# Filler matmuls on TensorE at kernel start and before the layer-norm transposes, in a two-layer hybrid attention kernel with manual semaphores

A Trainium2 kernel in raw Bass, reviewed for correctness before it was run.

## The reference

~~~python
import math
import jax, jax.numpy as jnp
from jax import lax
import numpy as np
D_MODEL = 2048
BATCH = 1
SEQ = 256
DEPTH = 2
HEAD_DIM = 128
A_HEADS = 8
A_DK = 128
A_DV = 128
A_CHUNK = 64
B_HEADS = 8
B_KV_GROUPS = 2
B_HPG = B_HEADS // B_KV_GROUPS
CMP_LEN = 32
CMP_STRIDE = 16
SLC_LEN = 64
N_SLC = 16
WIN = 512
B_QBLK = 64
C_HEADS = 8
MOBA_BLOCK = 256
MOBA_TOPK = 3
C_QBLK = 32
D_HEADS = 4
D_DK = 128
D_DV = 2 * D_DK
D_QBLK = 128
D_FF = ((8 * D_MODEL + 3 * 256 - 1) // (3 * 256)) * 256
DEEPNORM_ALPHA = (2 * DEPTH) ** 0.25
DEEPNORM_BETA = (8 * DEPTH) ** -0.25
N_EVEN = (DEPTH + 1) // 2
N_ODD = DEPTH // 2
NEG_INF = -1e30
FORCE_SCORE = 1e9
LN_EPS = 1e-5
RMS_EPS = 1e-6
AB_SPLITS = (A_HEADS * A_DK, A_HEADS * A_DK, A_HEADS * A_DV, A_HEADS * A_DV, B_HEADS * HEAD_DIM) + (B_KV_GROUPS * HEAD_DIM,) * 6 + (3 * B_HEADS,)
AB_IN = sum(AB_SPLITS)
AB_MIX = A_HEADS * A_DV + B_HEADS * HEAD_DIM
CD_SPLITS = (C_HEADS * HEAD_DIM,) * 3 + (D_HEADS * 2 * D_DK, D_HEADS * 2 * D_DK, D_HEADS * D_DV)
CD_IN = sum(CD_SPLITS)
CD_MIX = C_HEADS * HEAD_DIM + D_HEADS * D_DV
kernel_name = 'hybrid_hgrn2_nsa_moba_diffattn_deepnorm'
def _split(z, sizes):
    offs = np.cumsum(sizes)[:-1].tolist()
    return jnp.split(z, offs, axis=-1)
def _layer_norm(x, w, b):
    xf = x.astype(jnp.float32)
    mu = xf.mean(-1, keepdims=True)
    var = jnp.square(xf - mu).mean(-1, keepdims=True)
    return ((xf - mu) * lax.rsqrt(var + LN_EPS) * w.astype(jnp.float32) + b.astype(jnp.float32)).astype(x.dtype)
def _rms_norm(x, w):
    xf = x.astype(jnp.float32)
    return xf * lax.rsqrt(jnp.mean(xf * xf, -1, keepdims=True) + RMS_EPS) * w.astype(jnp.float32)
def _masked_softmax(s, mask):
    p = jax.nn.softmax(jnp.where(mask, s.astype(jnp.float32), NEG_INF), axis=-1)
    return p * mask
def _gather_blocks(blocks, idx):
    return jax.vmap(jax.vmap(lambda bl, ix: bl[ix]))(blocks, idx)
def _swiglu(h, w_in, w_out):
    g, u = jnp.split(h @ w_in, 2, axis=-1)
    return (jax.nn.silu(g) * u) @ w_out
def _hgrn2(q, f_raw, i, g, lb, norm_w):
    bsz, t_len, _ = q.shape
    dt = q.dtype
    nc = t_len // A_CHUNK
    f = lb + (1.0 - lb) * jax.nn.sigmoid(f_raw.astype(jnp.float32))
    logf = jnp.log(f)
    k = 1.0 - f
    qf = jax.nn.silu(q.astype(jnp.float32))
    def heads(z, d):
        return z.reshape(bsz, nc, A_CHUNK, A_HEADS, d).transpose(1, 0, 3, 2, 4)
    qc, kc, lc = heads(qf, A_DK), heads(k, A_DK), heads(logf, A_DK)
    vc = heads(i.astype(jnp.float32), A_DV)
    b = jnp.cumsum(lc, axis=3)
    b_last = b[..., -1:, :]
    q_t = qc * jnp.exp(b)
    k_t = kc * jnp.exp(-b)
    causal = jnp.tril(jnp.ones((A_CHUNK, A_CHUNK), dtype=bool))
    att = jnp.where(causal, jnp.einsum('nbhcd,nbhsd->nbhcs', q_t, k_t), 0.0)
    o_intra = jnp.einsum('nbhcs,nbhsv->nbhcv', att, vc)
    u = jnp.einsum('nbhcd,nbhcv->nbhdv', kc * jnp.exp(b_last - b), vc)
    decay = jnp.exp(b_last[..., 0, :])
    def step(state, inp):
        qt, dec, uu = inp
        o = jnp.einsum('bhcd,bhdv->bhcv', qt, state)
        return dec[..., None] * state + uu, o
    s0 = jnp.zeros((bsz, A_HEADS, A_DK, A_DV), jnp.float32)
    _, o_inter = lax.scan(step, s0, (q_t, decay, u))
    o = (o_intra + o_inter).transpose(1, 0, 3, 2, 4).reshape(bsz, t_len, A_HEADS, A_DV)
    gate = jax.nn.silu(g.astype(jnp.float32)).reshape(bsz, t_len, A_HEADS, A_DV)
    o = _rms_norm(o, norm_w) * gate
    return o.reshape(bsz, t_len, A_HEADS * A_DV).astype(dt)
def _cmp_to_slc(p, nb):
    ratio = SLC_LEN // CMP_STRIDE
    n_over = CMP_LEN // CMP_STRIDE
    ax = p.ndim - 1
    right = ratio * nb - p.shape[-1]
    pp = jnp.pad(p, [(0, 0)] * ax + [(n_over - 1, right)])
    terms = []
    for m in range(ratio):
        for n in range(n_over):
            st = m - n + n_over - 1
            terms.append(lax.slice_in_dim(pp, st, st + ratio * (nb - 1) + 1, stride=ratio, axis=ax))
    return sum(terms)
def _nsa(q, k_c, v_c, k_s, v_s, k_w, v_w, gate, pos_k, w1k, w2k, pos_v, w1v, w2v):
    bsz, t_len, _ = q.shape
    dt = q.dtype
    scale = HEAD_DIM ** -0.5
    qh = q.reshape(bsz, t_len, B_KV_GROUPS, B_HPG, HEAD_DIM).transpose(0, 2, 3, 1, 4)
    def kv(z):
        return z.reshape(bsz, t_len, B_KV_GROUPS, HEAD_DIM).transpose(0, 2, 1, 3)
    n_cmp = (t_len - CMP_LEN) // CMP_STRIDE + 1
    cidx = np.arange(n_cmp)[:, None] * CMP_STRIDE + np.arange(CMP_LEN)[None, :]
    def compress(z, pos, w1, w2):
        blk = kv(z)[:, :, cidx] + pos
        hid = jax.nn.silu(blk.reshape(bsz, B_KV_GROUPS, n_cmp, CMP_LEN * HEAD_DIM) @ w1)
        return hid @ w2
    k_cmp = compress(k_c, pos_k, w1k, w2k)
    v_cmp = compress(v_c, pos_v, w1v, w2v)
    cmp_end = jnp.arange(n_cmp) * CMP_STRIDE + (CMP_LEN - 1)
    nb = t_len // SLC_LEN
    n_sel = min(N_SLC, nb)
    k_slc = kv(k_s).reshape(bsz, B_KV_GROUPS, nb, SLC_LEN, HEAD_DIM)
    v_slc = kv(v_s).reshape(bsz, B_KV_GROUPS, nb, SLC_LEN, HEAD_DIM)
    wpad = ((0, 0), (0, 0), (WIN, 0), (0, 0))
    k_win = jnp.pad(kv(k_w), wpad)
    v_win = jnp.pad(kv(v_w), wpad)
    gates = jax.nn.sigmoid(gate.astype(jnp.float32)).reshape(bsz, t_len, B_KV_GROUPS, B_HPG, 3).transpose(0, 2, 3, 1, 4)
    nqb = t_len // B_QBLK
    q_blocks = qh.reshape(bsz, B_KV_GROUPS, B_HPG, nqb, B_QBLK, HEAD_DIM).transpose(3, 0, 1, 2, 4, 5)
    g_blocks = gates.reshape(bsz, B_KV_GROUPS, B_HPG, nqb, B_QBLK, 3).transpose(3, 0, 1, 2, 4, 5)
    starts = jnp.arange(nqb, dtype=jnp.int32) * B_QBLK
    jb = jnp.arange(nb)
    lpos = jnp.arange(SLC_LEN)
    def block(args):
        qb, gb, q0 = args
        t = q0 + jnp.arange(B_QBLK)
        s = jnp.einsum('bghqd,bgnd->bghqn', qb, k_cmp) * scale
        p_c = _masked_softmax(s, cmp_end[None, :] <= t[:, None])
        o_c = jnp.einsum('bghqn,bgnd->bghqd', p_c.astype(dt), v_cmp)
        p_slc = _cmp_to_slc(p_c.sum(axis=2), nb)
        cur = t // SLC_LEN
        valid = jb[None, :] <= cur[:, None]
        forced = (jb[None, :] == 0) | (jb[None, :] == cur[:, None]) | (jb[None, :] == cur[:, None] - 1)
        score = jnp.where(valid, jnp.where(forced, FORCE_SCORE, p_slc), NEG_INF)
        _, idx = lax.top_k(score, n_sel)
        ks = _gather_blocks(k_slc, idx)
        vs = _gather_blocks(v_slc, idx)
        s = jnp.einsum('bghqd,bgqnld->bghqnl', qb, ks) * scale
        kpos = idx[..., None] * SLC_LEN + lpos
        m_s = (kpos <= t[:, None, None])[:, :, None]
        s = s.reshape(s.shape[:4] + (n_sel * SLC_LEN,))
        m_s = m_s.reshape(m_s.shape[:4] + (n_sel * SLC_LEN,))
        p_s = _masked_softmax(s, m_s)
        o_s = jnp.einsum('bghqk,bgqkd->bghqd', p_s.astype(dt), vs.reshape(vs.shape[:3] + (n_sel * SLC_LEN, HEAD_DIM)))
        kw = lax.dynamic_slice_in_dim(k_win, q0, WIN + B_QBLK, axis=2)
        vw = lax.dynamic_slice_in_dim(v_win, q0, WIN + B_QBLK, axis=2)
        wpos = q0 - WIN + jnp.arange(WIN + B_QBLK)
        m_w = (wpos[None, :] <= t[:, None]) & (wpos[None, :] > t[:, None] - WIN) & (wpos[None, :] >= 0)
        s = jnp.einsum('bghqd,bgkd->bghqk', qb, kw) * scale
        p_w = _masked_softmax(s, m_w)
        o_w = jnp.einsum('bghqk,bgkd->bghqd', p_w.astype(dt), vw)
        return (gb[..., 0:1] * o_c + gb[..., 1:2] * o_s + gb[..., 2:3] * o_w).astype(dt)
    o = lax.map(block, (q_blocks, g_blocks, starts))
    return o.transpose(1, 0, 4, 2, 3, 5).reshape(bsz, t_len, B_HEADS * HEAD_DIM)
def _moba(q, k, v):
    bsz, t_len, _ = q.shape
    dt = q.dtype
    scale = HEAD_DIM ** -0.5
    nbm = -(-t_len // MOBA_BLOCK)
    t_pad = nbm * MOBA_BLOCK
    def heads(z):
        return z.reshape(bsz, t_len, C_HEADS, HEAD_DIM).transpose(0, 2, 1, 3)
    qh = heads(q)
    pad = ((0, 0), (0, 0), (0, t_pad - t_len), (0, 0))
    kp = jnp.pad(heads(k), pad)
    vp = jnp.pad(heads(v), pad)
    k_blk = kp.reshape(bsz, C_HEADS, nbm, MOBA_BLOCK, HEAD_DIM)
    v_blk = vp.reshape(bsz, C_HEADS, nbm, MOBA_BLOCK, HEAD_DIM)
    k_mean = k_blk.astype(jnp.float32).mean(axis=3).astype(dt)
    n_top = min(MOBA_TOPK, max(nbm - 1, 1))
    nqb = t_len // C_QBLK
    q_blocks = qh.reshape(bsz, C_HEADS, nqb, C_QBLK, HEAD_DIM).transpose(2, 0, 1, 3, 4)
    starts = jnp.arange(nqb, dtype=jnp.int32) * C_QBLK
    jb = jnp.arange(nbm)
    def block(args):
        qb, q0 = args
        t = q0 + jnp.arange(C_QBLK)
        cur = q0 // MOBA_BLOCK
        gate = jnp.einsum('bhqd,bhnd->bhqn', qb, k_mean).astype(jnp.float32)
        gate = jnp.where(jb < cur, gate, NEG_INF)
        _, idx = lax.top_k(gate, n_top)
        sel_ok = idx < cur
        ks = _gather_blocks(k_blk, idx)
        vs = _gather_blocks(v_blk, idx)
        s_sel = jnp.einsum('bhqd,bhqnld->bhqnl', qb, ks).reshape(bsz, C_HEADS, C_QBLK, n_top * MOBA_BLOCK)
        m_sel = jnp.broadcast_to(sel_ok[..., None], sel_ok.shape + (MOBA_BLOCK,)).reshape(s_sel.shape)
        k_own = lax.dynamic_slice_in_dim(kp, cur * MOBA_BLOCK, MOBA_BLOCK, axis=2)
        v_own = lax.dynamic_slice_in_dim(vp, cur * MOBA_BLOCK, MOBA_BLOCK, axis=2)
        s_own = jnp.einsum('bhqd,bhkd->bhqk', qb, k_own)
        opos = cur * MOBA_BLOCK + jnp.arange(MOBA_BLOCK)
        m_own = jnp.broadcast_to(opos[None, :] <= t[:, None], s_own.shape)
        s = jnp.concatenate([s_sel, s_own], axis=-1) * scale
        m = jnp.concatenate([m_sel, m_own], axis=-1)
        p = _masked_softmax(s, m).astype(dt)
        n_sel_keys = n_top * MOBA_BLOCK
        o = jnp.einsum('bhqk,bhqkd->bhqd', p[..., :n_sel_keys], vs.reshape(bsz, C_HEADS, C_QBLK, n_sel_keys, HEAD_DIM))
        return o + jnp.einsum('bhqk,bhkd->bhqd', p[..., n_sel_keys:], v_own)
    o = lax.map(block, (q_blocks, starts))
    return o.transpose(1, 0, 3, 2, 4).reshape(bsz, t_len, C_HEADS * HEAD_DIM)
def _diff_attn(q, k, v, lq1, lk1, lq2, lk2, subln_w, layer_idx):
    bsz, t_len, _ = q.shape
    dt = q.dtype
    scale = D_DK ** -0.5
    lam_init = 0.8 - 0.6 * math.exp(-0.3 * layer_idx)
    f32 = jnp.float32
    lam = (jnp.exp(jnp.sum(lq1.astype(f32) * lk1.astype(f32))) - jnp.exp(jnp.sum(lq2.astype(f32) * lk2.astype(f32))) + lam_init)
    qh = q.reshape(bsz, t_len, D_HEADS, 2, D_DK).transpose(0, 2, 3, 1, 4)
    kh = k.reshape(bsz, t_len, D_HEADS, 2, D_DK).transpose(0, 2, 3, 1, 4)
    vh = v.reshape(bsz, t_len, D_HEADS, D_DV).transpose(0, 2, 1, 3)
    nqb = t_len // D_QBLK
    q_blocks = qh.reshape(bsz, D_HEADS, 2, nqb, D_QBLK, D_DK).transpose(3, 0, 1, 2, 4, 5)
    starts = jnp.arange(nqb, dtype=jnp.int32) * D_QBLK
    kpos = jnp.arange(t_len)
    def block(args):
        qb, q0 = args
        t = q0 + jnp.arange(D_QBLK)
        s = jnp.einsum('bhmqd,bhmkd->bhmqk', qb, kh) * scale
        p = _masked_softmax(s, kpos[None, :] <= t[:, None])
        w = p[:, :, 0] - lam * p[:, :, 1]
        return jnp.einsum('bhqk,bhkv->bhqv', w.astype(dt), vh)
    o = lax.map(block, (q_blocks, starts))
    o = o.transpose(1, 0, 3, 2, 4).reshape(bsz, t_len, D_HEADS, D_DV)
    o = _rms_norm(o, subln_w) * (1.0 - lam_init)
    return o.reshape(bsz, t_len, D_HEADS * D_DV).astype(dt)
def setup_inputs(seed: int = 0) -> dict:
    key = jax.random.key(seed)
    ks = jax.random.split(key, 22)
    def nrm(k, shape, s):
        return jax.random.normal(k, shape, jnp.float32) * s
    return {
        'x': nrm(ks[0], (BATCH, SEQ, D_MODEL), 1.0),
        'ln_w': 1.0 + nrm(ks[1], (DEPTH, 2, D_MODEL), 0.05),
        'ln_b': nrm(ks[2], (DEPTH, 2, D_MODEL), 0.02),
        'ffn_w_in': nrm(ks[3], (DEPTH, D_MODEL, 2 * D_FF), D_MODEL ** -0.5),
        'ffn_w_out': nrm(ks[4], (DEPTH, D_FF, D_MODEL), DEEPNORM_BETA * D_FF ** -0.5),
        'ab_w_in': nrm(ks[5], (N_EVEN, D_MODEL, AB_IN), D_MODEL ** -0.5),
        'ab_w_out': nrm(ks[6], (N_EVEN, AB_MIX, D_MODEL), DEEPNORM_BETA * AB_MIX ** -0.5),
        'hgrn_lower_bounds': nrm(ks[7], (DEPTH + 1, A_HEADS * A_DK), 0.1),
        'hgrn_norm_w': 1.0 + nrm(ks[8], (N_EVEN, A_DV), 0.05),
        'nsa_cmp_pos_k': nrm(ks[9], (N_EVEN, CMP_LEN, HEAD_DIM), 0.02),
        'nsa_cmp_k_w1': nrm(ks[10], (N_EVEN, CMP_LEN * HEAD_DIM, HEAD_DIM), (CMP_LEN * HEAD_DIM) ** -0.5),
        'nsa_cmp_k_w2': nrm(ks[11], (N_EVEN, HEAD_DIM, HEAD_DIM), HEAD_DIM ** -0.5),
        'nsa_cmp_pos_v': nrm(ks[12], (N_EVEN, CMP_LEN, HEAD_DIM), 0.02),
        'nsa_cmp_v_w1': nrm(ks[13], (N_EVEN, CMP_LEN * HEAD_DIM, HEAD_DIM), (CMP_LEN * HEAD_DIM) ** -0.5),
        'nsa_cmp_v_w2': nrm(ks[14], (N_EVEN, HEAD_DIM, HEAD_DIM), HEAD_DIM ** -0.5),
        'cd_w_in': nrm(ks[15], (N_ODD, D_MODEL, CD_IN), D_MODEL ** -0.5),
        'cd_w_out': nrm(ks[16], (N_ODD, CD_MIX, D_MODEL), DEEPNORM_BETA * CD_MIX ** -0.5),
        'diff_lambda_q1': nrm(ks[17], (N_ODD, D_DK), 0.1),
        'diff_lambda_k1': nrm(ks[18], (N_ODD, D_DK), 0.1),
        'diff_lambda_q2': nrm(ks[19], (N_ODD, D_DK), 0.1),
        'diff_lambda_k2': nrm(ks[20], (N_ODD, D_DK), 0.1),
        'diff_subln_w': 1.0 + nrm(ks[21], (N_ODD, D_DV), 0.05),
    }
def reference(x, ln_w, ln_b, ffn_w_in, ffn_w_out, ab_w_in, ab_w_out, hgrn_lower_bounds, hgrn_norm_w,
              nsa_cmp_pos_k, nsa_cmp_k_w1, nsa_cmp_k_w2, nsa_cmp_pos_v, nsa_cmp_v_w1, nsa_cmp_v_w2,
              cd_w_in, cd_w_out, diff_lambda_q1, diff_lambda_k1, diff_lambda_q2, diff_lambda_k2, diff_subln_w):
    lb_all = jnp.cumsum(jax.nn.softmax(hgrn_lower_bounds.astype(jnp.float32), axis=0), axis=0)
    h = x
    for layer in range(DEPTH):
        if layer % 2 == 0:
            e = layer // 2
            (a_q, a_f, a_i, a_g, b_q, b_kc, b_vc, b_ks, b_vs, b_kw, b_vw, b_g) = _split(h @ ab_w_in[e], AB_SPLITS)
            o_a = _hgrn2(a_q, a_f, a_i, a_g, lb_all[layer], hgrn_norm_w[e])
            o_b = _nsa(b_q, b_kc, b_vc, b_ks, b_vs, b_kw, b_vw, b_g,
                       nsa_cmp_pos_k[e], nsa_cmp_k_w1[e], nsa_cmp_k_w2[e],
                       nsa_cmp_pos_v[e], nsa_cmp_v_w1[e], nsa_cmp_v_w2[e])
            mix = jnp.concatenate([o_a, o_b], axis=-1) @ ab_w_out[e]
        else:
            o_idx = layer // 2
            (c_q, c_k, c_v, d_q, d_k, d_v) = _split(h @ cd_w_in[o_idx], CD_SPLITS)
            o_c = _moba(c_q, c_k, c_v)
            o_d = _diff_attn(d_q, d_k, d_v, diff_lambda_q1[o_idx], diff_lambda_k1[o_idx],
                             diff_lambda_q2[o_idx], diff_lambda_k2[o_idx], diff_subln_w[o_idx], layer)
            mix = jnp.concatenate([o_c, o_d], axis=-1) @ cd_w_out[o_idx]
        h = _layer_norm(DEEPNORM_ALPHA * h + mix, ln_w[layer, 0], ln_b[layer, 0])
        h = _layer_norm(DEEPNORM_ALPHA * h + _swiglu(h, ffn_w_in[layer], ffn_w_out[layer]), ln_w[layer, 1], ln_b[layer, 1])
    return h
_drawn_inputs = setup_inputs
def setup_inputs(seed=0):
    import zlib
    import numpy as np
    out = dict(_drawn_inputs(seed))
    spreads = {}
    factors = {'hgrn_lower_bounds': 8.0,
     'hgrn_norm_w': 6.78,
     'nsa_cmp_pos_k': 36.512,
     'nsa_cmp_k_w1': 3.668,
     'nsa_cmp_k_w2': 3.89,
     'nsa_cmp_pos_v': 8.0,
     'diff_lambda_q1': 18.928,
     'diff_lambda_k1': 3.625,
     'diff_lambda_q2': 3.594,
     'diff_lambda_k2': 5.524,
     'diff_subln_w': 7.208}
    for name, (base, spread) in spreads.items():
        noise = np.random.default_rng([zlib.crc32(name.encode()), seed]).standard_normal(out[name].shape)
        drawn = base * np.exp(spread * noise) if base else spread * noise
        out[name] = __import__('jax').numpy.asarray(drawn.astype(out[name].dtype))
    for name, factor in factors.items():
        out[name] = (out[name] * factor).astype(out[name].dtype)
    return out
~~~

## The kernel before

This version passed the check below.

Parts that the change does not touch are left out, as marked.

~~~python
import math
from contextlib import ExitStack
import concourse.bass as bass
from concourse import mybir
F32 = mybir.dt.float32
F32R = mybir.dt.float32r
BF16 = mybir.dt.bfloat16
U32 = mybir.dt.uint32
ACT = mybir.ActivationFunctionType
ALU = mybir.AluOpType
AX = mybir.AxisListType
P = 128
T = 256
NT = T // P
D = 2048
KT = D // P
FF = 5632
HD = 128
CK = 2
CW = 512
UC = KT // CK
RAW_RING = 4
SPLIT_RING = 4
LOAD = 16 * CK
LEAD = SPLIT_RING - 1
NB = D // CW
CMP_LEN, CMP_STRIDE = 32, 16
NCMP = (T - CMP_LEN) // CMP_STRIDE + 1
HPG = 4
HCHUNK = 64
NHC = T // HCHUNK
ALPHA = 4 ** 0.25
SCALE = HD ** -0.5
NEG = -1e30
LN_EPS, RMS_EPS = 1e-5, 1e-6
LAM_INIT = 0.8 - 0.6 * math.exp(-0.3)
LN_EXP_SET = 6
SILU_SET = 18
EXP_CAP = 1.5e19
FFN_STEPS = FF // (2 * T)
FFN_CHUNKS = 2 * UC + 2 * NB
OUT_ORDER = [(0, 0), (1, 0), (0, 1), (1, 1), (2, 0), (2, 1), (3, 0), (3, 1)]
FFN_BANKS = [(4, 5), (6, 7), (0, 1), (2, 3)]
FFN_ACC = NB * (FFN_STEPS + 1)
AB_NSA = 4096
AB_KC, AB_KS, AB_GATE = AB_NSA + 1024, AB_NSA + 1536, AB_NSA + 2560
NGATE = 24
OUT_STREAM = ([(0, j) for j in range(UC - 1)] + [(1, j) for j in range(5)] + [(0, UC - 1)]
              + [(1, j) for j in range(5, UC)] + [(cb, j) for cb in range(2, NB) for j in range(UC)])
OUT0_END = OUT_STREAM.index((0, UC - 1)) + 1 - UC
UNITS0 = ["cmp", "keys", "values", "q0", "q1"] + [f"h{h}" for h in range(8)] + ["out"] * NB
UNITS1 = ["mv0", "mp0", "mp1", "mv1", "mp2", "mp3", "dv0", "dp0", "dp1", "dv1", "dp2", "dp3"] + ["out"] * NB
WORK1 = {2: ("moba", 0), 3: ("moba", 1), 5: ("moba", 2), 6: ("moba", 3),
         8: ("diff", 0), 9: ("diff", 1), 11: ("diff", 2), 12: ("diff", 3)}
FFN0 = len(UNITS0) * UC
L1 = FFN0 + FFN_CHUNKS * FFN_STEPS
FFN1 = L1 + len(UNITS1) * UC
N_IN0 = len(UNITS0) - NB
N_MAPS0 = 16
N_PLAIN0 = 8
N_NORM0 = 8
C_LB, C_NORM, C_SUB, C_LAM, C_POS, C_END = 0, 24, 25, 27, 31, 95
def nsa_head(u):
    return u - 5 if 5 <= u < 13 else None
def hgrn_head(u):
    return u - 6 if 6 <= u < 14 else None
def out_ktile(layer, j):
    k = CK * j
    return (k + 8) % KT if layer == 0 else k
def acc_act_count(layer, u):
    return layer * N_IN0 + u + 1
def acc_dve_count(layer, u):
    return layer * len(UNITS0) + u + 1
def tile_done_count(part):
    return part // 2 * (FFN_STEPS + 1) + (1 if part % 2 == 0 else FFN_STEPS + 1)
def build(nc, x, ln_w, ln_b, ffn_w_in, ffn_w_out, ab_w_in, ab_w_out, hgrn_lower_bounds, hgrn_norm_w,
          nsa_cmp_pos_k, nsa_cmp_k_w1, nsa_cmp_k_w2, nsa_cmp_pos_v, nsa_cmp_v_w1, nsa_cmp_v_w2,
          cd_w_in, cd_w_out, diff_lambda_q1, diff_lambda_k1, diff_lambda_q2, diff_lambda_k2,
          diff_subln_w, out):
    with ExitStack() as ctx:
        def sb(name, shape, dt=F32):
            return ctx.enter_context(nc.sbuf_tensor(name, shape, dt))
        def sem(name):
            return ctx.enter_context(nc.semaphore(name))
        res = sb("res", [P, NT, D])
        wb = sb("wb", [P, 2, D])
        w1 = wb[:].rearrange("p a (l j) -> p (a l) j", j=HD)
        xh = sb("xh", [P, KT, T], F32R)
        xl = sb("xl", [P, KT, T], F32R)
        oh = sb("oh", [P, KT, T], F32R)
        ol = sb("ol", [P, KT, T], F32R)
        fh, fl = oh[:, 0:4, :], ol[:, 0:4, :]
        raw = [sb(f"raw{i}", [P, CK, CW]) for i in range(RAW_RING)]
        wh = [sb(f"wh{i}", [P, CK, CW], F32R) for i in range(SPLIT_RING)]
        wl = [sb(f"wl{i}", [P, CK, CW], F32R) for i in range(SPLIT_RING)]
        scratch = sb("scratch", [P, 3, CK * T])
        xfull = [scratch[:, i, :].rearrange("p (k t) -> p k t", k=CK) for i in range(3)]
        blk = scratch[:].rearrange("p a b -> p (a b)")[:, 0:CMP_LEN * 2 * NCMP].rearrange(
            "p (l g n) -> p l g n", l=CMP_LEN, g=2)
        ident = sb("ident", [P, P])
        identb = sb("identb", [P, P], BF16)
        negmask = sb("negmask", [P, P], BF16)
        means = sb("means", [P, P])
        rows1 = sb("rows1", [P, P])
        rows2 = sb("rows2", [P, P])
        cols1 = sb("cols1", [P, P])
        cols2 = sb("cols2", [P, P])
        stats = sb("stats", [P, NT, NB, 6])
        mv = sb("mv", [P, NT, 2])
        lnvar = sb("lnvar", [P, NT])
        rstd = sb("rstd", [P, NT])
        shift = sb("shift", [P, 1])
        eps_ln = sb("eps_ln", [P, 1])
        eps_rms = sb("eps_rms", [P, 1])
        one = sb("one", [P, 1])
        kT = sb("kT", [P, 4, T])
        vnat = sb("vnat", [P, NT, CW])
        qT = sb("qT", [P, 8, T])
        mx = sb("mx", [P, 2])
        negmx = sb("negmx", [P, 2])
        rowsum = sb("rowsum", [P, 2, 2])
        fac = sb("fac", [P, 2, 2])
        prob = [sb(f"prob{i}", [P, 3 * P]) for i in range(2)]
        pT = sb("pT", [P, 3 * P])
        of = sb("of", [P, 2, T])
        sq = sb("sq", [P, 2, T])
        rootb = sq
        lam = sb("lam", [P, 8])
        cT = sb("cT", [P, 4, T])
        fs = cT[:, 0:2, :]
        ff = cT[:, 2:4, :]
        gw = sq[:].rearrange("p a t -> p (a t)")[:, 0:KT * NGATE].rearrange("p (k n) -> p k n", k=KT)
        gwh = sb("gwh", [P, KT, NGATE], F32R)
        gwl = sb("gwl", [P, KT, NGATE], F32R)
        gateT = of[0:NGATE, 0, :]
        gates = sb("gates", [P, NT, NGATE])
        hid = sb("hid", [P, 2 * NCMP])
        w2 = sb("w2", [P, 2, HD])
        kcmp = sb("kcmp", [P, 2 * NCMP])
        vcmp = sb("vcmp", [NCMP, 2, HD])
        cmask = sb("cmask", [P, NT * HPG, NCMP])
        cneg = sb("cneg", [P, NT * HPG, NCMP])
        pc = [sb(f"pc{g}", [P, NT * HPG, NCMP]) for g in range(2)]
        cmx = sb("cmx", [P, NT * HPG])
        csum = sb("csum", [P, NT * HPG])
        pcT = sb("pcT", [NCMP, T])
        lbc = sb("lbc", [P, 2, 8])
        lbt = sb("lbt", [P, 3, 8])
        lbm = sb("lbm", [P, 2, 8])
        omask = sb("omask", [P, NT, P], U32)
        reset = sb("reset", [P, T])
        hx = sb("hx", [P, 3, T])
        hv = sb("hv", [P, NT, HD])
        hg = sb("hg", [P, T])
        hk = sb("hk", [P, T])
        hb = sb("hb", [P, T])
        hs = sb("hs", [P, T])
        he = sb("he", [P, T])
        hn = sb("hn", [P, 2, T])
        hdec = sb("hdec", [P, NHC])
# ... lines 161 to 163 left out
        bank = [ctx.enter_context(nc.psum_tensor(f"bank{i}", [P, CW], F32)) for i in range(8)]
        scores_ps, pT_ps, o_ps, misc_ps = bank[4], bank[5], bank[6], bank[7]
        def pair(ap):
            return ap[:].rearrange("p (a t) -> p a t", a=2)
        def acc_banks(u):
            return (bank[0], bank[1]) if u % 2 == 0 else (bank[2], bank[3])
        def row_cols(i):
            return pT_ps[:, i * P:(i + 1) * P]
# ... lines 172 to 177 left out
        acc_act = sem("acc_act")
        acc_dve = sem("acc_dve")
        x_loaded = [sem(f"x_loaded{q}") for q in range(NB)]
        rows_loaded = sem("rows_loaded")
# ... lines 182 to 204 left out
        ffn_hl = sem("ffn_hl")
        ffn_acc = sem("ffn_acc")
        s_scores = sem("s_scores")
        s_negmx = sem("s_negmx")
# ... lines 209 to 281 left out
        def _(sp):
# ... lines 283 to 310 left out
            def mixers(layer, units, c0):
                for u, kind in enumerate(units):
                    for k in range(UC):
                        c = c0 + u * UC + k
                        cb, j = OUT_STREAM[(u - len(units) + NB) * UC + k] if kind == "out" else (None, k)
                        if c >= RAW_RING:
                            load(c, c % RAW_RING, *unit_chunk(layer, kind, cb, j))
# ... lines 318 to 328 left out
            for q in range(NB):
                cols = slice(q * CW, (q + 1) * CW)
                sp.dma_start(res[:, :, cols], x_view[:, :, cols]).then_inc(x_loaded[q], 16)
                if q == 1:
                    load(0, 0, *unit_chunk(0, UNITS0[0], None, 0))
            for c in range(1, RAW_RING):
                load(c, c, *unit_chunk(0, UNITS0[0], None, c))
            for i, src in enumerate((ln_w, ln_b)):
                sp.dma_start(rows1[64 * i:64 * i + 64, :], src.rearrange("a b (k c) -> (a b k) c", c=P)).then_inc(rows_loaded, 16)
# ... lines 338 to 348 left out
            sp.dma_start(w2[:, 1, :], nsa_cmp_v_w2[0]).then_inc(small_loaded, 16)
            mixers(0, UNITS0, 0)
            ffn(0, FFN0)
            mixers(1, UNITS1, L1)
            ffn(1, FFN1)
            for q in range(NB):
# ... lines 355 to 364 left out
        def _(pool):
# ... lines 366 to 371 left out
            step(pool.affine_select(out=ident[:], in_=ident[:], compare_op=ALU.not_equal, fill=1.0, base=0,
                                    pattern=[[-1, P]], channel_multiplier=1))
            pool.tensor_copy(identb[:], ident[:]).then_inc(const_ready, 1)
            pool.memset(rows2[:], 0.0).then_inc(const_ready, 1)
            pool.memset(means[:], 1.0 / HD).then_inc(const_ready, 1)
# ... lines 377 to 428 left out
        def _(act):
# ... lines 430 to 449 left out
            def turned_hi(e, b):
                act.wait_ge(x_full, UC * e + b + 1)
                nc.scalar.activation(xh[:, CK * b:CK * b + CK, :], xfull[b % 3], ACT.Copy).then_inc(x_hi, 1)
            def layer_norm(n):
                act.wait_ge(var_ready, n + 1)
# ... lines 455 to 485 left out
            def read_acc(kind, u):
                A, B = acc_banks(u)
# ... lines 488 to 572 left out
            def ffn_half(half, used, count):
                g = bank[2 * half]
                act.wait_ge(chunk_used, used)
                nc.scalar.activation(fs, pair(g), ACT.Silu).then_inc(ffn_silu, 1)
# ... lines 577 to 586 left out
            for b in range(3):
                turned_hi(0, b)
                split(b)
            for u, kind in enumerate(UNITS0):
                for k in range(UC):
                    c = u * UC + k
                    if k == 0 and 1 <= u <= N_IN0:
                        act.wait_ge(chunk_used, c)
                        read_acc(UNITS0[u - 1], u - 1).then_inc(acc_act, 1)
                    if u == 0:
                        split(c + LEAD)
# ... lines 598 to 657 left out
            for b in range(3):
                turned_hi(2, b)
            for u, kind in enumerate(UNITS1):
                for k in range(UC):
                    c = L1 + u * UC + k
                    if k == 0 and 1 <= u <= len(UNITS1) - NB:
                        act.wait_ge(chunk_used, c)
                        read_acc(UNITS1[u - 1], u - 1).then_inc(acc_act, 1)
                    if u == 0:
                        split(c + LEAD)
# ... lines 668 to 676 left out
        def _(dve):
# ... lines 678 to 690 left out
            def turned_full(e, b):
                ps = pair(bank[2 + b % 6])
                dve.wait_ge(x_turned, UC * e + b + 1)
                if b >= 3:
# ... lines 695 to 703 left out
            def turned_lo(e, b):
                s = slice(CK * b, CK * b + CK)
                dve.wait_ge(x_hi, UC * e + b + 1)
                nc.vector.tensor_tensor(xl[:, s, :], xfull[b % 3], xh[:, s, :].bitcast(F32), ALU.subtract).then_inc(x_lo, 1)
            def turned_start(e):
                turned_full(e, 0)
# ... lines 710 to 739 left out
            def out_block(layer, cb, n_in, used, residual):
                if cb == 0:
                    dve.wait_ge(res_ready, residual)
                add_block(cb, *acc_banks(n_in + cb), used, acc_dve, acc_dve_count(layer, n_in + cb), 2 * layer)
            def layer_norm(n, c=None):
                step(nc.vector.engine_nop())
# ... lines 746 to 777 left out
            def read_acc(kind, u):
                A, B = acc_banks(u)
# ... lines 780 to 833 left out
            def hgrn(h, k):
                u = 5 + h
                A, B = acc_banks(u)
                if k == 2:
# ... lines 838 to 842 left out
                    nc.vector.tensor_scalar(hk[:], hx[:, 1, :], -1.0, 1.0, ALU.mult, ALU.add)
                    nc.vector.tensor_tensor(hg[:], B[:, T:2 * T], hx[:, 2, :], ALU.mult).then_inc(acc_dve, 1)
                if k == 3:
                    dve.wait_ge(s_hlog, h + 1)
# ... lines 847 to 918 left out
            def ffn_half(half, count):
                dve.wait_ge(ffn_silu, count)
                nc.vector.tensor_tensor(ff, pair(bank[2 * half + 1]), fs, ALU.mult).then_inc(ffn_h, 1)
                dve.wait_ge(ffn_hh, count)
                s = slice(2 * half, 2 * half + 2)
                nc.vector.tensor_tensor(fl[:, s, :], ff, fh[:, s, :].bitcast(F32), ALU.subtract).then_inc(ffn_hl, 1)
            def ffn_block(cb, used, count, part=None):
                a, b = FFN_BANKS[cb]
                dve.wait_ge(ffn_acc, count - NB)
                add_block(cb, bank[a], bank[b], used, ffn_acc, count, part)
            block_end = {2 * UC + 2: 0, 2 * UC + 3: 1, 2 * UC + 5: 2, 2 * UC + 7: 3}
            def ffn_step(layer, c0, i, last=False):
                for n in range(FFN_CHUNKS + 1):
# ... lines 932 to 936 left out
                    if n - 1 in block_end:
                        cb = block_end[n - 1]
                        ffn_block(cb, i * FFN_CHUNKS + (c0 + n), i * NB + (FFN_ACC * layer + NB + cb + 1),
                                  2 * layer + 1 if last else None)
            turned_full(0, 0)
# ... lines 942 to 947 left out
            split(2)
            for u, kind in enumerate(UNITS0):
                for k in range(UC):
                    c = u * UC + k
                    if block_done(u - N_IN0, k) is not None:
                        out_block(0, block_done(u - N_IN0, k), N_IN0, c, 1)
                    if k == 0 and 1 <= u <= N_IN0 and UNITS0[u - 1][0] != "h":
                        dve.wait_ge(chunk_used, c)
                        read_acc(UNITS0[u - 1], u - 1).then_inc(acc_dve, 1)
                    if u == 0:
                        turned_slot(0, k, c + LEAD)
# ... lines 959 to 1018 left out
            def feed_forward(layer, c0, e, units, u_last):
# ... lines 1020 to 1022 left out
                for _ in range(NB):
                    dve.sem_inc(ffn_acc, 1)
                for n in range(FFN_CHUNKS + 1):
                    if n in (UC, 2 * UC):
# ... lines 1027 to 1032 left out
                    if n - 1 in block_end:
                        cb = block_end[n - 1]
                        if cb == 0:
                            dve.wait_ge(res_ready, e + 1)
                        ffn_block(cb, c0 + n, FFN_ACC * layer + NB + cb + 1)
                with dve.Fori(1, FFN_STEPS - 1) as i:
                    ffn_step(layer, c0, i)
                ffn_step(layer, c0, FFN_STEPS - 1, last=True)
                layer_norm(2 * layer + 1, c0 + FFN_STEPS * FFN_CHUNKS + LEAD - 1)
            feed_forward(0, FFN0, 1, UNITS0, len(UNITS0) - 1)
            turned_start(2)
            for u, kind in enumerate(UNITS1):
                for k in range(UC):
                    c = L1 + u * UC + k
                    n_in = len(UNITS1) - NB
                    if block_done(u - n_in, k) is not None:
                        out_block(1, block_done(u - n_in, k), n_in, c, 3)
                    if k == 0 and 1 <= u <= n_in:
                        dve.wait_ge(chunk_used, c)
                        read_acc(UNITS1[u - 1], u - 1).then_inc(acc_dve, 1)
                    if u == 0:
                        turned_slot(2, k, c + LEAD)
# ... lines 1055 to 1057 left out
                    if u and c + 1 < FFN1:
                        split(c + LEAD)
            feed_forward(1, FFN1, 3, UNITS1, len(UNITS1) - 1)
            dve.wait_ge(lnw_loaded, 32 * 4)
            def weighted(q):
# ... lines 1063 to 1079 left out
        def _(pe):
            def turned(e):
                for b in range(UC):
                    ps = bank[2 + b % 6]
                    if e and b % 2 == 0:
                        pe.wait_ge(x_normed, NB * (e - 1) + b // 2 + 1)
# ... lines 1086 to 1097 left out
            def by_weights(c, j, n, acc, start):
                s = c % SPLIT_RING
                for k in range(CK):
                    for w, low in parts(s):
                        x_part = xl if low else xh
                        ins = nc.tensor.matmul(acc, w[:, k, n * P:(n + 1) * P], x_part[:, CK * j + k, :],
                                               start=start and k == 0 and w is wh[s] and not low,
# ... lines 1105 to 1116 left out
            def project(layer, u, kind, c, j):
                A, B = acc_banks(u)
                pe.wait_ge(lo_done, c + 1)
                if j == 0 and u >= 2:
                    pe.wait_ge(acc_dve, acc_dve_count(layer, u - 2))
                    if (UNITS0, UNITS1)[layer][u - 2] != "out":
                        pe.wait_ge(acc_act, acc_act_count(layer, u - 2))
                if u == 0:
# ... lines 1125 to 1127 left out
                if kind == "out":
                    kt = out_ktile(layer, j)
                    for t, acc in enumerate((A, B)):
                        ins = by_tokens(c, (kt, kt + 1), t, acc[:], slice(0, CW), j == 0, last, (oh, ol))
                        if last and t == 0 and u == (len(UNITS0), len(UNITS1))[layer] - 1:
                            ins.then_inc(tile_done, 1)
                elif kind in ("values", "mv0", "mv1", "dv0", "dv1"):
                    for t, acc in enumerate((A, B)):
                        ins = by_tokens(c, kts, t, acc[:], slice(0, CW), j == 0, last, (xh, xl))
                else:
                    for n in range(4):
                        acc = (A, B)[n // 2]
                        ins = by_weights(c, j, n, acc[:, (n % 2) * T:(n % 2 + 1) * T], j == 0 and n % 2 == 0)
                ins.then_inc(chunk_used, 1)
            def mm(ps, w, x_part, start=True, stop=True):
                return nc.tensor.matmul(ps, w, x_part, start=start, stop=stop, skip_group_check=True)
            def map_scores(m, q, k):
                if m:
                    pe.wait_ge(s_exp, m)
                mm(scores_ps[:, 0:P], q[:, 0:P], k[:, 0:P], True, False)
                mm(scores_ps[:, 0:P], identb[:], negmask[:], False, True)
                mm(scores_ps[:, P:3 * P], q[:, P:2 * P], k, False, False)
                mm(scores_ps[:, 2 * P:3 * P], identb[:], negmask[:], False, True).then_inc(s_scores, 1)
            def map_turn(n, p):
                pe.wait_ge(s_prob, n + 1)
# ... lines 1153 to 1157 left out
            def map_values(n, v_cols, acc, start, stop):
                pe.wait_ge(s_pTc, n + 1)
                mm(acc, vnat[:, 0, v_cols], pT[:, 0:T], start, False)
                return mm(acc[:, P:T], vnat[:, 1, v_cols], pT[:, T:T + P], False, stop)
            def nsa(h, k):
                g = h // HPG
                if k == 0:
                    if h == 0 or h == HPG:
                        pe.wait_ge(acc_act, acc_act_count(0, 3 + g))
                        pe.wait_ge(acc_dve, acc_dve_count(0, 3 + g))
                    map_scores(2 * h, qT[:, h, :], kT[:, g, :])
                    pe.wait_ge(s_pc, g + 1)
# ... lines 1170 to 1178 left out
                if k == 3:
                    if h:
                        pe.wait_ge(s_ol, h)
                    mm(o_ps[:, 0:T], vcmp[:, g, :], pcT[:], True, False)
                    map_values(2 * h, slice(g * HD, (g + 1) * HD), o_ps[:, 0:T], False, False).then_inc(s_pv, 1)
                if k == 4:
# ... lines 1185 to 1187 left out
            def hgrn(h, k):
# ... lines 1189 to 1192 left out
                        pe.wait_ge(s_cz, 2)
                    pe.wait_ge(acc_act, acc_act_count(0, 5 + h))
                    for t in range(NT):
                        ins = nc.tensor.transpose(misc_ps[:, t * P:(t + 1) * P], hv[:, t, :], ident[:])
                    ins.then_inc(s_hvT, 1)
                if k == 4:
                    pe.wait_ge(s_hv, h + 1)
                    pe.wait_ge(s_hqk, h + 1)
                    for t in range(NT):
                        s = slice(t * P, (t + 1) * P)
                        mm(misc_ps[:, s], hn[:, 0, s], he[:, s], t == 0, True)
                    for t in range(NT):
                        ins = nc.tensor.transpose(misc_ps[:, T + t * P:T + (t + 1) * P], hn[:, 1, t * P:(t + 1) * P], ident[:])
                    ins.then_inc(s_hA, 1)
                if k == 5:
                    pe.wait_ge(s_hk2, h + 1)
                    for n in (0, 2, 1):
                        if n == 1:
                            pe.wait_ge(s_hu_even, h + 1)
                        t, r = n // 2, slice((n % 2) * HCHUNK, (n % 2 + 1) * HCHUNK)
                        ins = mm(misc_ps[:, n * HD:(n + 1) * HD], hk2[r, t, :], hv[r, t, :], n == 0, True)
                        if n == 2:
                            ins.then_inc(s_hu_even, 1)
                    ins.then_inc(s_hu, 1)
                if k == 6:
                    pe.wait_ge(s_hatt, h + 1)
                    pe.wait_ge(s_hstate, h + 1)
                    for t in range(NT):
                        s = slice(t * P, (t + 1) * P)
                        mm(misc_ps[:, s], hv[:, t, :], hatt[:, t, :], t == 0, False)
                    for n in range(1, NHC):
                        s = slice(n * HCHUNK, (n + 1) * HCHUNK)
                        ins = mm(misc_ps[:, s], hstate[:, n - 1, :], he[:, s], False, True)
                    ins.then_inc(s_ho, 1)
                if k == 7:
                    pe.wait_ge(s_sq, h + 1)
                    mm(misc_ps[:, 0:T], means[:], sq[:, 0, :]).then_inc(s_ms, 1)
            def moba(i, k):
                m, head = N_MAPS0 + 2 * i, N_PLAIN0 + 2 * i
                if k in (0, 1):
                    if k == 0:
                        pe.wait_ge(acc_act, acc_act_count(1, moba_unit(i)))
                        pe.wait_ge(acc_dve, acc_dve_count(1, moba_unit(i)))
                    map_scores(m + k, kT[:, k, :], kT[:, 2 + k, :])
                if k in (2, 4):
                    map_turn(m + (k - 2) // 2, prob[(k - 2) // 2])
                if k in (3, 5):
                    j = (k - 3) // 2
                    pe.wait_ge(s_ol, head + j)
                    v = (2 * i + j) % 4 * HD
                    map_values(m + j, slice(v, v + HD), o_ps[:, 0:T], True, True).then_inc(s_pv, 1)
            def moba_unit(i):
                return 1 + i + i // 2
            def diff(d, k):
                m, n, r = 24 + 2 * d, 24 + d, N_NORM0 + d
                if k in (0, 1):
                    if k == 0:
                        pe.wait_ge(acc_act, acc_act_count(1, 6 + moba_unit(d)))
                        pe.wait_ge(acc_dve, acc_dve_count(1, 6 + moba_unit(d)))
                    map_scores(m + k, kT[:, k, :], kT[:, 2 + k, :])
                if k == 3:
                    map_turn(n, prob[0])
                if k == 4:
                    pe.wait_ge(s_ol, 16)
                    pe.wait_ge(s_of, r)
                    for t in range(2):
                        v = (d % 2) * 2 * HD + t * HD
                        ins = map_values(n, slice(v, v + HD), o_ps[:, t * T:(t + 1) * T], t == 0, True)
                    ins.then_inc(s_pv, 1)
                if k == 5:
                    pe.wait_ge(s_root, r)
                    pe.wait_ge(s_sq, r + 1)
                    mm(misc_ps[:, 0:T], means[:], sq[:, 0, :], True, False)
                    mm(misc_ps[:, 0:T], means[:], sq[:, 1, :], False, True).then_inc(s_ms, 1)
            def out_ready_for(layer, j):
                if layer == 0:
                    if j == 0:
                        pe.wait_ge(s_ol, N_PLAIN0)
                    if j >= 4:
                        pe.wait_ge(s_fol, 2 * (j - 4) + 2)
                else:
                    if j == 0:
                        pe.wait_ge(s_ol, 16)
                    if j >= 4:
                        pe.wait_ge(s_fol, N_NORM0 + (j - 4) + 1)
            def ffn_step(layer, c0, i, first=False):
                acc0 = FFN_ACC * layer
                h0 = 2 * FFN_STEPS * layer
                for n in range(FFN_CHUNKS):
                    c = c0 + n
                    pe.wait_ge(lo_done, i * FFN_CHUNKS + (c + 1))
                    if n < 2 * UC:
                        half, j = n // UC, n % UC
                        if first and half == 0:
                            pe.wait_ge(x_lo, UC * (2 * layer + 1) + j + 1)
                        if j == 0:
                            pe.wait_ge(ffn_acc, i * NB + (acc0 + 3 + half))
                        for m in range(4):
                            acc = bank[2 * half + m // 2]
                            ins = by_weights(c, j, m, acc[:, (m % 2) * T:(m % 2 + 1) * T], j == 0 and m % 2 == 0)
                    else:
                        cb, kk = OUT_ORDER[n - 2 * UC]
                        if kk == 0:
                            if cb < 2:
                                pe.wait_ge(ffn_acc, i * NB + (acc0 + 1 + cb))
                            else:
                                pe.wait_ge(ffn_h, i * 2 + (h0 + cb - 1))
                        if cb == 0:
                            pe.wait_ge(ffn_hl, i * 2 + (h0 + kk + 1))
                        for t in range(NT):
                            ins = by_tokens(c, (CK * kk, CK * kk + 1), t, bank[FFN_BANKS[cb][t]][:], slice(0, CW),
                                            kk == 0, kk == 1, (fh, fl))
                            if kk == 1 and t == 0 and cb == NB - 1:
                                ins.then_inc(tile_done, 1)
                    ins.then_inc(chunk_used, 1)
            pe.wait_ge(const_ready, 1)
            turned(0)
            for u, kind in enumerate(UNITS0):
                for k in range(UC):
                    if kind == "out":
                        cb, j = OUT_STREAM[(u - N_IN0) * UC + k]
                        if cb == 0:
                            out_ready_for(0, j)
                        project(0, N_IN0 + cb, kind, u * UC + k, j)
                    else:
                        project(0, u, kind, u * UC + k, k)
                    if u == 0 and k == 3:
                        pe.wait_ge(const_ready, 10)
                        pe.wait_ge(rows_loaded, 16 * 11)
                        nc.tensor.transpose(row_cols(0), rows1[:], ident[:])
                        nc.tensor.transpose(row_cols(1), rows2[:], ident[:]).then_inc(rows_turned, 1)
                    if u == 0 and k == 6:
                        pe.wait_ge(s_lam, 1)
                        mm(misc_ps[:, 0:2], means[:], lam[:, 0:2]).then_inc(s_lam_ps, 1)
                    if u in (1, 3) and k == 2:
                        i = u // 2
                        pe.wait_ge(s_blk, i + 1)
                        pe.wait_ge(w1_loaded, 16 * (i + 1))
                        if i == 0:
                            pe.wait_ge(s_lam_e, 1)
                        else:
                            pe.wait_ge(s_gates, 1)
                        for l in range(CMP_LEN):
                            ins = mm(misc_ps[:, 0:2 * NCMP], w1[:, l, :], blk[:, l].rearrange("p g n -> p (g n)"),
                                     l == 0, l == CMP_LEN - 1)
                        ins.then_inc(s_hid_ps, 1)
                    if u == 1 and k == 4:
                        pe.wait_ge(s_hid, 1)
                        mm(misc_ps[:, 64:64 + 2 * NCMP], w2[:, 0, :], hid[:]).then_inc(s_cmp_ps, 1)
                    if u == 3 and k == 4:
                        pe.wait_ge(s_hid, 2)
                        for g in range(2):
                            ins = mm(misc_ps[0:NCMP, T + g * HD:T + (g + 1) * HD], hid[:, g * NCMP:(g + 1) * NCMP],
                                     w2[:, 1, :], g == 0, True)
                        ins.then_inc(s_cmp_ps, 1)
                    if u == 2 and k == 3:
                        pe.wait_ge(s_gwl, 1)
                        pe.wait_ge(s_cmp, 1)
                        for kt in range(KT):
                            for w, x_part in ((gwh, xh), (gwh, xl), (gwl, xh)):
                                ins = mm(misc_ps[0:NGATE, 0:T], w[:, kt, :], x_part[:, kt, :],
                                         kt == 0 and w is gwh and x_part is xh, kt == KT - 1 and w is gwl)
                        ins.then_inc(s_gate_ps, 1)
                    if u == 2 and k == 4:
                        pe.wait_ge(s_gate_c, 1)
                        for t in range(NT):
                            ins = nc.tensor.transpose(misc_ps[:, t * NGATE:(t + 1) * NGATE], gateT[:, t * P:(t + 1) * P],
                                                      ident[0:NGATE, 0:NGATE])
                        ins.then_inc(s_gate_T, 1)
                    if u in (4, 5) and k == 0:
                        g = u - 4
                        pe.wait_ge(acc_act, acc_act_count(0, 3 + g))
                        pe.wait_ge(acc_dve, acc_dve_count(0, 3 + g))
                        pe.wait_ge(s_cmp, 2)
                        if g:
                            pe.wait_ge(s_cz, 1)
                        for t in range(NT):
                            for h in range(HPG):
                                at = (t * HPG + h) * NCMP
                                ins = mm(misc_ps[:, at:at + NCMP], qT[:, HPG * g + h, t * P:(t + 1) * P],
                                         kcmp[:, g * NCMP:(g + 1) * NCMP], t == 0 and h == 0, True)
                        ins.then_inc(s_cs, 1)
                    if nsa_head(u) is not None:
                        nsa(nsa_head(u), k)
                    if hgrn_head(u) is not None:
                        hgrn(hgrn_head(u), k)
            turned(1)
            ffn_step(0, FFN0, 0, first=True)
            with pe.Fori(1, FFN_STEPS) as i:
                ffn_step(0, FFN0, i)
            turned(2)
            for u, kind in enumerate(UNITS1):
                for k in range(UC):
                    if kind == "out":
                        cb, j = OUT_STREAM[(u - len(UNITS1) + NB) * UC + k]
                        if cb == 0:
                            out_ready_for(1, j)
                        project(1, len(UNITS1) - NB + cb, kind, L1 + u * UC + k, j)
                    else:
                        project(1, u, kind, L1 + u * UC + k, k)
                    if u in WORK1:
                        what, i = WORK1[u]
                        (moba if what == "moba" else diff)(i, k)
            turned(3)
            ffn_step(1, FFN1, 0, first=True)
            with pe.Fori(1, FFN_STEPS) as i:
                ffn_step(1, FFN1, i)
_INS = ['x', 'ln_w', 'ln_b', 'ffn_w_in', 'ffn_w_out', 'ab_w_in', 'ab_w_out', 'hgrn_lower_bounds', 'hgrn_norm_w',
        'nsa_cmp_pos_k', 'nsa_cmp_k_w1', 'nsa_cmp_k_w2', 'nsa_cmp_pos_v', 'nsa_cmp_v_w1', 'nsa_cmp_v_w2',
        'cd_w_in', 'cd_w_out', 'diff_lambda_q1', 'diff_lambda_k1', 'diff_lambda_q2', 'diff_lambda_k2', 'diff_subln_w']
_OUTS = [((1, T, D), 'float32')]
def kernel(**inputs):
    import numpy as _np
    import concourse.bacc as _bacc
    from concourse import mybir as _mybir
    from concourse.bass_utils import run_bass_kernel_spmd as _run
    nc = _bacc.Bacc("TRN2", target_bir_lowering=False, num_devices=1)
    arrays, args = {}, []
    for name in _INS:
        a = _np.ascontiguousarray(inputs[name])
        arrays[f"in_{name}_dram"] = a
        args.append(nc.dram_tensor(f"in_{name}_dram", a.shape, _mybir.dt.from_np(a.dtype), kind="ExternalInput").ap())
    for i, (shape, dtype) in enumerate(_OUTS):
        dt = _mybir.dt.from_np(_np.dtype(dtype))
        args.append(nc.dram_tensor(f"out_{i}_dram", shape, dt, kind="ExternalOutput").ap())
    build(nc, *args)
    r = _run(nc, [arrays], core_ids=[0])
    return r.results[0]["out_0_dram"]
~~~

## The change

The change keeps the PE array busy through stretches where it would otherwise idle, so that its clock does not fall back to the throttled rate. Twenty small bf16 identity products run before the first transposes, and seventeen 512-column products run while the layer norms after the mixers and after the first feed-forward are computed. Their results are discarded into `bank[0]`. Each later burst first waits for the VectorE count that is meant to show the accumulator bank has been drained.

~~~diff
--- before.py
+++ after.py
@@ -41,8 +41,9 @@
 FFN_CHUNKS = 2 * UC + 2 * NB
 OUT_ORDER = [(0, 0), (1, 0), (0, 1), (1, 1), (2, 0), (2, 1), (3, 0), (3, 1)]
 FFN_BANKS = [(4, 5), (6, 7), (0, 1), (2, 3)]
 FFN_ACC = NB * (FFN_STEPS + 1)
+WARM_START, WARM_NORM = 20, 17
 AB_NSA = 4096
 AB_KC, AB_KS, AB_GATE = AB_NSA + 1024, AB_NSA + 1536, AB_NSA + 2560
 NGATE = 24
 OUT_STREAM = ([(0, j) for j in range(UC - 1)] + [(1, j) for j in range(5)] + [(0, UC - 1)]
@@ -1304,9 +1305,14 @@
                                             kk == 0, kk == 1, (fh, fl))
                             if kk == 1 and t == 0 and cb == NB - 1:
                                 ins.then_inc(tile_done, 1)
                     ins.then_inc(chunk_used, 1)
+            def stay_warm():
+                for _ in range(WARM_NORM):
+                    mm(bank[0][:], xh[:, 0, 0:P], xh[:, 0:2, :].rearrange("p k t -> p (k t)"))
             pe.wait_ge(const_ready, 1)
+            for _ in range(WARM_START):
+                mm(bank[0][:, 0:P], identb[:], identb[:])
             turned(0)
             for u, kind in enumerate(UNITS0):
                 for k in range(UC):
                     if kind == "out":
@@ -1375,12 +1381,16 @@
                     if nsa_head(u) is not None:
                         nsa(nsa_head(u), k)
                     if hgrn_head(u) is not None:
                         hgrn(hgrn_head(u), k)
+            pe.wait_ge(acc_dve, acc_dve_count(0, len(UNITS0) - 2))
+            stay_warm()
             turned(1)
             ffn_step(0, FFN0, 0, first=True)
             with pe.Fori(1, FFN_STEPS) as i:
                 ffn_step(0, FFN0, i)
+            pe.wait_ge(ffn_acc, FFN_ACC - 1)
+            stay_warm()
             turned(2)
             for u, kind in enumerate(UNITS1):
                 for k in range(UC):
                     if kind == "out":
@@ -1392,8 +1402,10 @@
                         project(1, u, kind, L1 + u * UC + k, k)
                     if u in WORK1:
                         what, i = WORK1[u]
                         (moba if what == "moba" else diff)(i, k)
+            pe.wait_ge(acc_dve, acc_dve_count(1, len(UNITS1) - 2))
+            stay_warm()
             turned(3)
             ffn_step(1, FFN1, 0, first=True)
             with pe.Fori(1, FFN_STEPS) as i:
                 ffn_step(1, FFN1, i)
~~~

## The check

The check is the build for the chip, then a run in the instruction-level simulator with its race detector on. The run must end, and the outputs must be finite and agree with the reference within bounds. The ways it can end:

A. it passes
B. a data race: two accesses to the same memory (SBUF, PSUM or DRAM) that nothing orders, a PSUM bank conflict among them
C. a semaphore race: a wait that different increments can meet, or an increment or clear that is not ordered with a wait and can change what the wait sees
D. deadlock or hang: instructions wait on each other for ever, whether the build finds the cycle, the simulator stops, or the run times out
E. NaN or inf turns up in an output or on the way
F. wrong values: finite, but they differ from the reference by more than the check allows
G. a read of memory that was never written or still holds another tile's data, or an access out of bounds
H. the build refuses the kernel: no space, an operand or instruction that the hardware rules do not allow, or a check of the builder such as low-precision accumulation
I. the chip stops the program with an error

## The review, before the run

The change adds only PE instructions and PE waits. The questions are who still needs `bank[0]`, whether the operands are stable, and whether the waits can be met.

**Start burst.** `mm(bank[0][:, 0:P], identb[:], identb[:])` follows `pe.wait_ge(const_ready, 1)`. The first increment shown sits on `pool.tensor_copy(identb[:], ident[:])`, so both `ident` and `identb` are written. `turned(0)` uses banks 2 to 7. Unit 0 reopens bank 0 with a start flag, in PE order. Safe.

**Operands of `stay_warm`.** `xh[:, 0:2, :]` flattens to 512 contiguous F32R columns, and the stationary operand is 128×128. F32R operands and a 512-wide output are already used by `by_tokens`. The next writer of `xh` is ACT in `turned_hi`. It waits on `x_full`, which follows `x_turned`, which comes from PE transposes issued after the burst. Safe.

**After the first feed-forward.** `FFN_STEPS` is 5632/512 = 11, so `FFN_ACC` = 4·12 = 48 and the wait is for 47.
- In the last step (i = 10), block cb = 2 has count 40 + 4 + 3 = 47.
- `FFN_BANKS[2]` is `(0, 1)`, so count 47 means bank 0 has been read.
- Block 3 is still open, but in banks 2 and 3.

Safe.

**After the layer 1 mixers.** `UNITS1` has 12 + 4 = 16 units, so the last is u = 15, in banks 2 and 3. The wait names u = 14, which is even and lives in `(bank[0], bank[1])`. Its count is 17 + 14 + 1 = 32. Bank 0 is free. Safe.

**After the layer 0 mixers: the place that deserves the least trust.** The same formula is used, but the parity differs.
- `UNITS0` has 5 + 8 + 4 = 17 units, so the last output block is `N_IN0 + cb` = 13 + 3 = 16.
- `acc_banks(16)` is `(bank[0], bank[1])`. Bank 0 therefore holds the finished token-tile 0 of output columns 1536 to 2047.
- The new wait is `acc_dve_count(0, 17 - 2)` = 15 + 1 = 16. That is the drain of unit 15, which lives in banks 2 and 3.
- The drain of unit 16 is the increment to 17, and PE does not wait for it.

VectorE reads bank 0 in `add_block` for cb = 3, once PE has signalled the tile or chunk. PE may meanwhile finish the last chunk, find `acc_dve` already at 16, and begin seventeen start-flagged matmuls over all 512 columns of bank 0.

Nothing else closes the gap:
- `tile_done` and `chunk_used` run from PE to VectorE and order only the earlier matmuls before the read.
- The `x_normed` wait is inside `turned(1)`, after the burst.
- The `ffn_acc` wait that formerly protected bank 0 is in `ffn_step`, later still.

The early `tile_done` may let VectorE finish tile 0 in time on some schedules, but that is timing and not an order. The Trainium skill's PSUM page says a TensorE write and a VectorE access to one bank and quadrant at once is a collision that hardware does not arbitrate. If the burst comes first, the residual takes products of `xh` and values go wrong. A race detector should report the unordered read and write before the output comparison.

**Deadlock.** VectorE reaches 16, 47 and 32 without needing anything from the bursts. None seen.

**Semaphores.** The visible increments of `acc_dve` and `ffn_acc` come from VectorE in program order. No ambiguous wait is added.

**Build and numerics.** One bank per matmul, legal dtypes and finite operands. The burst results are dropped everywhere except at the layer 0 site.

Chances: A 7, B 82, C 2, D 1, E 1, F 5, G 1, H 1, I 0.

Forecast: B

## The result

The version failed with a data race.

~~~text
PsumBankConflict: PSUM bank conflict (core 0): DVE READ(bank0) and the earlier PE WRITE(bank0) both use PSUM bank 0, partitions 0-31, and nothing orders them: the earlier instruction is PE instruction #3273 and engine DVE is only synchronized with PE instructions through #3254. Two engines may not access one 2048-byte PSUM bank within the same 32-partition quadrant at the same time, reads included and whether or not their bytes overlap (here partitions 0-127 on PE and 0-127 on DVE): the bank is one single-ported RAM per partition and the hardware does not arbitrate. On trn2 the NEFF runs to completion and NRT reports TRAINIUM_NC_ERROR_TYPE_PSUM_COLLISION (NRT_EXEC_COMPLETED_WITH_ERR, code 1004), a colliding read can return corrupted data and a colliding Activation or DVE write is mostly dropped; measured for every pairing of a PE write, an Activation read or write and a DVE read or write in one block, clean across quadrants and across banks. Order the two with a semaphore wait, or put them on different banks. (neuron-cc's scheduler fences such pairs, in a pass concourse does not run; Tile serializes the accesses to each PSUM bank.)
Prior Instruction I-9558 :  PE Matmult out=[dt.float32@bank0_set:[[512, 128], [1, 512]]] in=[dt.float32r@xh_set:[[4096, 128], [1, 512]], dt.float32r@xh_set:[[4096, 128], [1, 128]]] start_tensor_calc=True stop_tensor_calc=True tile_size=(128, 128) tile_position=(0, 0) 
Current Instruction I-4588 : DVE TensorTensor wait:S[tile_done]>=1 out=[dt.float32@res_set+1536:[[4096, 128], [1, 512]]] in=[dt.float32@bank0_set:[[512, 128], [1, 512]], dt.float32@res_set+1536:[[4096, 128], [1, 512]]] op=AluOpType.add  update:S[tile_added]++1
~~~

## The repair

A later version passed the same check. Against the failing version:

~~~diff
--- before.py
+++ after.py
@@ -1300,21 +1300,21 @@
                                 pe.wait_ge(ffn_h, i * 2 + (h0 + cb - 1))
                         if cb == 0:
                             pe.wait_ge(ffn_hl, i * 2 + (h0 + kk + 1))
                         for t in range(NT):
                             ins = by_tokens(c, (CK * kk, CK * kk + 1), t, bank[FFN_BANKS[cb][t]][:], slice(0, CW),
                                             kk == 0, kk == 1, (fh, fl))
                             if kk == 1 and t == 0 and cb == NB - 1:
                                 ins.then_inc(tile_done, 1)
                     ins.then_inc(chunk_used, 1)
-            def stay_warm():
+            def stay_warm(acc):
                 for _ in range(WARM_NORM):
-                    mm(bank[0][:], xh[:, 0, 0:P], xh[:, 0:2, :].rearrange("p k t -> p (k t)"))
+                    mm(acc[:], xh[:, 0, 0:P], xh[:, 0:2, :].rearrange("p k t -> p (k t)"))
             pe.wait_ge(const_ready, 1)
             for _ in range(WARM_START):
                 mm(bank[0][:, 0:P], identb[:], identb[:])
             turned(0)
             for u, kind in enumerate(UNITS0):
                 for k in range(UC):
                     if kind == "out":
                         cb, j = OUT_STREAM[(u - N_IN0) * UC + k]
                         if cb == 0:
@@ -1377,40 +1377,40 @@
                                 at = (t * HPG + h) * NCMP
                                 ins = mm(misc_ps[:, at:at + NCMP], qT[:, HPG * g + h, t * P:(t + 1) * P],
                                          kcmp[:, g * NCMP:(g + 1) * NCMP], t == 0 and h == 0, True)
                         ins.then_inc(s_cs, 1)
                     if nsa_head(u) is not None:
                         nsa(nsa_head(u), k)
                     if hgrn_head(u) is not None:
                         hgrn(hgrn_head(u), k)
             pe.wait_ge(acc_dve, acc_dve_count(0, len(UNITS0) - 2))
-            stay_warm()
+            stay_warm(acc_banks(len(UNITS0) - 2)[0])
             turned(1)
             ffn_step(0, FFN0, 0, first=True)
             with pe.Fori(1, FFN_STEPS) as i:
                 ffn_step(0, FFN0, i)
             pe.wait_ge(ffn_acc, FFN_ACC - 1)
-            stay_warm()
+            stay_warm(bank[FFN_BANKS[2][0]])
             turned(2)
             for u, kind in enumerate(UNITS1):
                 for k in range(UC):
                     if kind == "out":
                         cb, j = OUT_STREAM[(u - len(UNITS1) + NB) * UC + k]
                         if cb == 0:
                             out_ready_for(1, j)
                         project(1, len(UNITS1) - NB + cb, kind, L1 + u * UC + k, j)
                     else:
                         project(1, u, kind, L1 + u * UC + k, k)
                     if u in WORK1:
                         what, i = WORK1[u]
                         (moba if what == "moba" else diff)(i, k)
             pe.wait_ge(acc_dve, acc_dve_count(1, len(UNITS1) - 2))
-            stay_warm()
+            stay_warm(acc_banks(len(UNITS1) - 2)[0])
             turned(3)
             ffn_step(1, FFN1, 0, first=True)
             with pe.Fori(1, FFN_STEPS) as i:
                 ffn_step(1, FFN1, i)
 _INS = ['x', 'ln_w', 'ln_b', 'ffn_w_in', 'ffn_w_out', 'ab_w_in', 'ab_w_out', 'hgrn_lower_bounds', 'hgrn_norm_w',
         'nsa_cmp_pos_k', 'nsa_cmp_k_w1', 'nsa_cmp_k_w2', 'nsa_cmp_pos_v', 'nsa_cmp_v_w1', 'nsa_cmp_v_w2',
         'cd_w_in', 'cd_w_out', 'diff_lambda_q1', 'diff_lambda_k1', 'diff_lambda_q2', 'diff_lambda_k2', 'diff_subln_w']
 _OUTS = [((1, T, D), 'float32')]
 def kernel(**inputs):
~~~

## Why

**The fault.** In the failing version `stay_warm` always writes `bank[0]`, while the wait before each call is written for the second-to-last accumulation: the second-to-last unit after the mixers, the second-to-last block after the first feed-forward. The two agree only when that accumulation lives in bank 0. For units, `acc_banks` decides this by parity: even units use `(bank[0], bank[1])`, odd units `(bank[2], bank[3])`.

The layer 0 site works out as follows:
- `UNITS0` has 5 + 8 + 4 = 17 units, so `N_IN0` is 13 and the last output block, `cb` = 3, is unit 16.
- Unit 16 is even, so its token-tile 0 lies in `bank[0]`.
- `pe.wait_ge(acc_dve, acc_dve_count(0, len(UNITS0) - 2))` waits for 15 + 1 = 16, the drain of unit 15, which lives in banks 2 and 3.
- The drain of unit 16 is count 17, and no PE wait before the burst asks for it.

**How the message arises.** PE puts `tile_done` on the last tile-0 matmul of the last output unit. It then runs the tile-1 matmuls, passes the wait at 16 and starts the burst into bank 0. VectorE adds tile 0 into the residual after waiting for that signal.

The report shows both sides. The VectorE instruction has `wait:S[tile_done]>=1`, reads `bank0_set` and writes `res_set+1536`. Column 1536 is 3 · 512, the start of block `cb` = 3, and `tile_done_count(0)` is 1, so this is the residual add before the first layer norm of layer 0.

The PE instruction writes 512 columns of `bank0_set` from 512 columns and 128 columns of `xh_set`, which is the matmul in `stay_warm`. VectorE is synchronized with PE through #3254, and the burst write is #3273. `tile_done` orders only what PE issued up to its increment, so nothing orders the burst against the read. Here the burst write is the earlier of the pair and hits the same bytes the read needs.

**The repair.** `stay_warm(acc)` takes its bank from the caller. The call that removes the fault is `stay_warm(acc_banks(len(UNITS0) - 2)[0])` at the layer 0 site. It gives `acc_banks(15)[0]`, which is `bank[2]`, the bank of the very unit whose drain the unchanged wait covers.

`turned(1)` also writes bank 2, but on PE, after the burst and in program order. This is a cure and not a silencing: the unit waited for and the bank overwritten now come from the same expression, and the version passed.

The other two call sites keep their bank:
- `bank[FFN_BANKS[2][0]]` is `bank[0]`. The wait `FFN_ACC - 1` = 47 is the count of block 2 in the last step (40 + 4 + 3), which used banks 0 and 1.
- `acc_banks(len(UNITS1) - 2)[0]` is `acc_banks(14)[0]`, also `bank[0]`. `UNITS1` has 16 units, so there the parity was already right.

By these counts, waiting for 17 and keeping bank 0 should also order the two, with a later start for the burst (not run; the body of `add_block` is left out).

**Not settled.** The run stopped at the report, so how far the output would have differed is not shown. Which of the seventeen burst matmuls is #3273 cannot be counted, because the body of `by_tokens` is left out. No timing is shown, so whether the bursts gain speed is open.

## On a chip

Yes, it can do harm on a chip: the Trainium skill's PSUM page says hardware does not arbitrate a TensorE write against a VectorE read on one bank and quadrant at the same time, and that such a run ends with status 1004 and mostly wrong data in the colliding read. Even without overlap in time, the code shows that a burst which runs first replaces the finished sums by products of `xh`, which VectorE would then add to the residual. How often the timing falls that way on a chip is not shown.

## The review in hindsight

The forecast was right, and in the right place. The deciding step was to compute the unit's parity at each call site instead of trusting one formula: "`acc_banks(16)` is `(bank[0], bank[1])`" against "The new wait is `acc_dve_count(0, 17 - 2)` = 15 + 1 = 16. That is the drain of unit 15, which lives in banks 2 and 3." The tool's `res_set+1536` read of `bank0_set` is the block the review named, "output columns 1536 to 2047".

The review also went through the remaining semaphores, by direction or by position, and noted that `tile_done` and `chunk_used` order only the earlier matmuls. That matches the report's "only synchronized with PE instructions through #3254".

Its verdict on the other two sites holds up: the repair leaves both on `bank[0]` and the run passes. It left open whether VectorE's signal was "the tile or chunk"; the report shows `tile_done`. That does not touch the argument.

## What to carry to other kernels

When a write to a fixed PSUM bank is placed behind a counted wait, work out for every call site which buffer that count releases. With buffers that alternate by parity, the same expression can be right for one layer and wrong for another that has an odd number of units. Derive the bank and the wait from one unit index, as the repair does at the two mixer sites, and check that nothing else still uses that bank. Discarded results still occupy their bank, so a filler matmul needs the same ordering against earlier readers as a real one.
